# A change to a kernel

A Trainium2 kernel in Tile for eight cores. Each change is traced through the code before it is run; then its result is given, and at the end why.

## The inputs

From the reference program:

~~~python
D_MODEL = 1024
BATCH = 1
SEQ = 256
DEPTH = 2
N_A_LAYERS = DEPTH // 2
N_B_LAYERS = DEPTH - N_A_LAYERS
EPS = 1e-6
D_RNN = D_MODEL
RG_HEADS = 4
RG_BLOCK = D_RNN // RG_HEADS
CONV_W = 4
RG_C = 8.0
HEAD_DIM = 128
N_HEADS = D_MODEL // HEAD_DIM
D_ATT = N_HEADS * HEAD_DIM
MOBA_BLOCK = 256
MOBA_TOPK = 3
Q_CHUNK = 16
NEG_INF = -1e30
kernel_name = 'hawk_moba_yoco_hybrid'
_drawn_inputs = setup_float32
def setup_float32(seed: int = 0) -> dict:
    key = jax.random.key(0)
    ks = jax.random.split(key, 24)
    f32 = jnp.float32
    def nrm(k, shape, scale):
        return scale * jax.random.normal(k, shape, f32)
    a0 = jax.random.uniform(ks[12], (N_A_LAYERS, D_RNN), f32, 0.9, 0.999)
    s0 = a0 ** (1.0 / RG_C)
    return {
        'x': nrm(ks[0], (BATCH, SEQ, D_MODEL), 1.0),
        'c': nrm(ks[1], (BATCH, D_MODEL), 1.0),
        'mod_w': nrm(ks[2], (DEPTH, D_MODEL, 3 * D_MODEL), 0.5 * D_MODEL ** -0.5),
        'mod_b': nrm(ks[3], (DEPTH, 3 * D_MODEL), 0.02),
        'norm_g': 1.0 + nrm(ks[4], (DEPTH, D_MODEL), 0.02),
        'rg_w_in': nrm(ks[5], (N_A_LAYERS, D_MODEL, 2 * D_RNN), D_MODEL ** -0.5),
        'rg_conv_w': nrm(ks[6], (N_A_LAYERS, CONV_W, D_RNN), CONV_W ** -0.5),
        'rg_conv_b': nrm(ks[7], (N_A_LAYERS, D_RNN), 0.01),
        'rg_w_a': nrm(ks[8], (N_A_LAYERS, RG_HEADS, RG_BLOCK, RG_BLOCK), RG_BLOCK ** -0.5),
        'rg_b_a': nrm(ks[9], (N_A_LAYERS, D_RNN), 0.01),
        'rg_w_x': nrm(ks[10], (N_A_LAYERS, RG_HEADS, RG_BLOCK, RG_BLOCK), RG_BLOCK ** -0.5),
        'rg_b_x': nrm(ks[11], (N_A_LAYERS, D_RNN), 0.01),
        'rg_lambda': jnp.log(s0) - jnp.log1p(-s0),
        'rg_w_out': nrm(ks[13], (N_A_LAYERS, D_RNN, D_MODEL), D_RNN ** -0.5),
        'kv_norm_g': 1.0 + nrm(ks[14], (D_MODEL,), 0.02),
        'kv_mod_w': nrm(ks[15], (D_MODEL, 2 * D_MODEL), 0.5 * D_MODEL ** -0.5),
        'kv_mod_b': nrm(ks[16], (2 * D_MODEL,), 0.02),
        'w_kv': nrm(ks[17], (D_MODEL, 2 * D_ATT), D_MODEL ** -0.5),
        'att_w_in': nrm(ks[18], (N_B_LAYERS, D_MODEL, 2 * D_ATT), D_MODEL ** -0.5),
        'att_w_out': nrm(ks[19], (N_B_LAYERS, D_ATT, D_MODEL), D_ATT ** -0.5),
        'final_norm_g': 1.0 + nrm(ks[20], (D_MODEL,), 0.02),
    }
def setup_float32(seed=0):
    import zlib
    import numpy as np
    out = dict(_drawn_inputs(seed))
    spreads = {}
    factors = {'norm_g': 8.0,
     'rg_conv_b': 7.406,
     'rg_b_a': 8.0,
     'rg_b_x': 8.0,
     'kv_norm_g': 8.0,
     'kv_mod_b': 8.0,
     'final_norm_g': 2.957}
    for name, (base, spread) in spreads.items():
        noise = np.random.default_rng([zlib.crc32(name.encode()), seed]).standard_normal(out[name].shape)
        drawn = base * np.exp(spread * noise) if base else spread * noise
        out[name] = jnp.asarray(drawn.astype(out[name].dtype))
    for name, factor in factors.items():
        out[name] = (out[name] * factor).astype(out[name].dtype)
    return out
def setup_inputs():
    return {k: jnp.asarray(v).astype(jnp.bfloat16) for k, v in setup_float32(0).items()}
~~~

## The kernel

This version passes the check below.

~~~python
import concourse.bass as bass
from concourse import mybir
from concourse.libnrt import PhysicalAddress, get_dma_mask_from_physical, logical_to_physical_core_id
AF = mybir.ActivationFunctionType
ALU = mybir.AluOpType
AX = mybir.AxisListType
BF = mybir.dt.bfloat16
F32 = mybir.dt.float32
F16 = mybir.dt.float16
ALL = ("core_a", "core_b", "hbm")
G8 = [list(range(8))]
EPS = 1e-6
YS = 1.0 / 16
SC = 128.0 ** -0.5
def input_shard_spec():
    return {
        "c": (None, ALL),
        "mod_w": (None, ALL, None),
        "kv_mod_w": (ALL, None),
        "rg_conv_w": (None, None, ("core_a", "core_b")),
        "rg_conv_b": (None, ("core_a", "core_b")),
        "rg_w_a": (None, ("core_a", "core_b"), None, "hbm"),
        "rg_w_x": (None, ("core_a", "core_b"), None, "hbm"),
        "rg_b_a": (None, ALL),
        "rg_b_x": (None, ALL),
        "rg_lambda": (None, ALL),
        "rg_w_out": (None, None, ALL),
    }
def kernel(tc, ins, outs):
    nc = tc.nc
    with tc.tile_pool(name="sb", bufs=1) as sb, tc.tile_pool(
        name="ps", bufs=1, space=bass.MemoryType.PSUM
    ) as ps, tc.manual_schedule():
        _body(tc, nc, sb, ps, ins, outs)
def _body(tc, nc, sb, ps, ins, outs):
    V, S, P, T, Q = nc.vector, nc.scalar, nc.gpsimd, nc.tensor, nc.sync
    def st(name, shape, dt=BF):
        return sb.tile(list(shape), dt, name=name)
    def pt(name, shape, bank, dt=F32):
        return ps.tile(list(shape), dt, name=name, tag=f"b{bank}")
    def after(ins_, dep):
        tc.add_manual_dep(
            ins_.ins, dep.ins.name,
            mybir.DependencyInfo(mybir.DependencyClass.Sync, mybir.DependencyReason.DATA),
            reason="pace the loads",
        )
        return ins_
    cT = st("cT", [128, 1])
    wm0 = st("wm0", [128, 2048])
    xs = st("xs", [128, 2, 1024])
    prm = st("prm", [48, 128])
    prg = st("prg", [16, 128])
    prc = st("prc", [16, 128])
    prk = st("prk", [32, 128])
    wu = st("wu", [128, 8, 256])
    wg = st("wg", [128, 8, 128])
    wa = st("wa", [128, 2, 128])
    wx = st("wx", [128, 2, 128])
    wmr = st("wmr", [128, 6144])
    wo = st("wo", [128, 8, 128])
    wk = st("wk", [128, 4, 8, 128])
    w2 = st("w2", [128, 8, 1024])
    fg = st("fg", [128, 256])
    m0a = st("m0a", [128, 8, 16], F32)
    mra = st("mra", [128, 8, 40], F16)
    mga = st("mga", [128, 8, 8], F32)
    ya = [st(f"ya{h}", [128, 8, 128], F16) for h in range(2)]
    xa = st("xa", [128, 8, 2, 128], F16)
    sa = st("sa", [8, 2, 128])
    xr = st("xr", [128, 8, 32], F16)
    oa = st("oa", [128, 8, 32], F16)
    fa = [st(f"fa{h}", [128, 4, 256]) for h in range(2)]
    with tc.collective(
        replica_groups=G8,
        shared_outs=[t[:] for t in (m0a, mra, mga, ya[0], ya[1], xa, sa, xr, oa, *fa)],
        sems=13,
    ) as cc:
        _rest(**locals())
    outv = outs[0][0].rearrange("(h r s) (j c) -> h j s r c", h=2, s=32, j=4)
    for h in range(2):
        for j in range(4):
            (Q if j % 2 == 0 else S).dma_start(out=outv[h, j], in_=fa[h][32 * j : 32 * j + 32, :, :])
def _rest(tc, nc, sb, ps, ins, outs, V, S, P, T, Q, st, pt, after, cT, wm0, xs, prm, prg, prc, prk, wu, wg, wa, wx,
          wmr, wo, wk, w2, fg, m0a, mra, mga, ya, xa, sa, xr, oa, fa, cc):
    S.dma_start(out=cT[:], in_=ins["c"].rearrange("a p -> p a"))
    Q.dma_start(out=wm0[:], in_=ins["mod_w"][0, :, 0:2048])
    Q.dma_start(out=prm[0:48, :], in_=ins["mod_b"].rearrange("l (m p) -> (l m) p", p=128))
    xv = ins["x"][0].rearrange("(t p) d -> p t d", p=128)
    for t in range(2):
        Q.dma_start(out=xs[:, t, :], in_=xv[:, t, :])
    S.dma_start(out=prg[:], in_=ins["norm_g"].rearrange("l (m p) -> (l m) p", p=128))
    S.preload_act_table_set("natural_log_exp_and_others")
    wz = st("wz", [128, 512])
    V.memset(wz[:], 0.0)
    ones = st("ones", [128, 128])
    V.memset(ones[:], 1.0)
    inv = st("inv", [8, 128])
    V.memset(inv[:], 1.0 / 1024)
    epsc = st("epsc", [128, 1], F32)
    V.memset(epsc[:], EPS)
    us = st("us", [128, 2, 260], F16)
    V.memset(us[:, :, 0:3], 0.0)
    ident = st("ident", [128, 128])
    P.affine_select(
        out=ident[:], in_=ones[:], pattern=[[1, 128]], compare_op=ALU.is_equal,
        fill=0.0, base=0, channel_multiplier=-1,
    )
    rows = {}
    at = 0
    for name, ap in (
        ("conv_w", ins["rg_conv_w"][0].rearrange("j (h p) -> (j h) p", p=128)),
        ("conv_b", ins["rg_conv_b"].rearrange("a (h p) -> (a h) p", p=128)),
        ("lam", ins["rg_lambda"]),
        ("b_a", ins["rg_b_a"]),
        ("b_x", ins["rg_b_x"]),
    ):
        n = ap.shape[0]
        rows[name] = (at, at + n)
        P.dma_start(out=prc[at : at + n, :], in_=ap[:, :])
        at += n
    nprc = at
    mkq = st("mkq", [128, 128])
    P.affine_select(
        out=mkq[:], in_=wz[:, 0:128], pattern=[[-1, 128]], compare_op=ALU.is_ge,
        fill=-1e30, base=0, channel_multiplier=1,
    )
    misc = pt("misc", [128, 512], 4)
    def warm(n, bank, cols=256):
        spare = pt("spare", [128, 256], bank)
        for _ in range(n):
            T.matmul(spare[:, 0:cols], lhsT=wz[:, 0:128], rhs=wz[:, 0:cols], start=True, stop=True)
    pid = Q.partition_id()
    vpid = V.partition_id()
    w_in = ins["rg_w_in"][0].rearrange("(k p) c -> p k c", p=128)
    def load_u(k):
        return Q.dma_start(out=wu[:, k : k + 4, :], in_=w_in[:, k : k + 4, bass.ds((pid // 2) * 256, 256)])
    load_u(0)
    warm(14, 6)
    ce = st("ce", [128, 1], F32)
    V.tensor_scalar(ce[:], cT[:], -80.0, None, ALU.max)
    S.activation(ce[:], ce[:], AF.Exp, scale=-1.0)
    id8 = st("id8", [48, 48])
    V.tensor_scalar(id8[:], ident[0:48, 0:48], 0.125, None, ALU.mult)
    V.tensor_scalar(ce[:], ce[:], 1.0, None, ALU.add)
    V.reciprocal(ce[:], ce[:])
    cs = st("cs", [128, 1], F16)
    V.tensor_tensor(cs[:], ce[:], cT[:], ALU.mult)
    for h in range(2):
        V.memset(fa[h][:], 0.0)
    pr = st("pr", [128, 16], F32)
    ng = st("ng", [128, 16], F32)
    def par(name, a=0, b=None):
        lo, hi = rows[name]
        return pr[:, lo + a : (hi if b is None else lo + b)]
    if True:
        sems = list(cc.sems)
        def ag(dst, src, pat="R p f -> S p R f", **kw):
            sem = sems.pop(0)
            inc = cc.remote_dma_broadcast_einops(dst, src, remote_sem=sem, repeat=pat, **kw)
            cc.wait_inc(sem, inc, acquire=[dst])
        def a2a(dst, src):
            sem = sems.pop(0)
            inc = cc.remote_dma_broadcast_einops(
                dst[:], src.rearrange("p (S s) -> p S s", S=8), remote_sem=sem, rearrange="R p S s -> S p R s")
            cc.wait_inc(sem, inc, acquire=[dst[:]])
        def gather_rank0(dst, src):
            pair = [sems.pop(0), sems.pop(0)]
            for arm in tc.SwitchCoreId([mybir.EngineType.Pool], n=128):
                r, base = arm.logical % 8, arm.logical - arm.logical % 8
                to = PhysicalAddress.from_phys(logical_to_physical_core_id(base, arm.node_id_4), node_id=arm.node_id_4)
                masks = [
                    get_dma_mask_from_physical(logical_to_physical_core_id(base + i, arm.node_id_4), to.phys)
                    for i in range(8)
                ]
                cc.remote_dma(dst[r // 4][:, r % 4, :], src, remote_sem=pair[r // 4], pid=to.pnc, routing_id=to.rid,
                              dma_engine_mask=masks[r])
                if r == 0:
                    for h in range(2):
                        cc.wait_inc(pair[h], sum(m.bit_count() for m in masks[4 * h : 4 * h + 4]), acquire=[dst[h][:]])
        ngp = pt("ngp", [128, 16], 5)
        T.matmul(ngp[:], lhsT=prg[:], rhs=ident[0:16, 0:16], start=True, stop=True)
        V.tensor_copy(ng[:], ngp[:])
        T.matmul(misc[:, 128:144], lhsT=prm[0:48, :], rhs=id8[:, 0:16], start=True, stop=False)
        for m in range(16):
            mv = T.matmul(misc[:, 128 + m : 129 + m], lhsT=wm0[:, 128 * m : 128 * m + 128], rhs=cs[:], start=False, stop=(m == 15))
        m0s = st("m0s", [128, 16], F32)
        V.tensor_copy(m0s[:, 0:8], misc[:, 128:136])
        V.scalar_tensor_tensor(m0s[:, 8:16], misc[:, 136:144], 0.125, ng[:, 0:8], ALU.add, ALU.mult)
        ag(m0a[:], m0s[:])
        after(load_u(4), mv)
        Q.dma_start(out=wg[:], in_=w_in[:, :, bass.ds(pid * 128 + 1024, 128)])
        Q.dma_start(out=wa[:], in_=ins["rg_w_a"][0, 0].rearrange("(h p) c -> p h c", p=128))
        Q.dma_start(out=wx[:], in_=ins["rg_w_x"][0, 0].rearrange("(h p) c -> p h c", p=128))
        Q.dma_start(out=wmr[:, 0:1024], in_=ins["mod_w"][0, :, 2048:3072])
        Q.dma_start(out=wmr[:, 1024:3072], in_=ins["mod_w"][1, :, 0:2048])
        Q.dma_start(out=prk[0:16, :], in_=ins["kv_mod_b"].rearrange("(m p) -> m p", p=128))
        Q.dma_start(out=prk[16:24, :], in_=ins["kv_norm_g"].rearrange("(m p) -> m p", p=128))
        Q.dma_start(out=wmr[:, 3072:5120], in_=ins["kv_mod_w"][:, :])
        Q.dma_start(out=wo[:], in_=ins["rg_w_out"][0].rearrange("(p k) c -> p k c", k=8))
        w_qg = ins["att_w_in"][0].rearrange("(k p) (t c) -> p k t c", p=128, t=2)
        w_kv = ins["w_kv"].rearrange("(k p) (t c) -> p k t c", p=128, t=2)
        def load_k(i, a=0, b=8):
            src, t = ((w_qg, 0), (w_kv, 0), (w_kv, 1), (w_qg, 1))[i]
            return Q.dma_start(out=wk[:, i, a:b, :], in_=src[:, a:b, t, bass.ds(pid * 128, 128)])
        load_k(0)
        load_k(1)
        Q.dma_start(out=wmr[:, 5120:6144], in_=ins["mod_w"][1, :, 2048:3072])
        ss = st("ss", [128, 3], F32)
        sqj = st("sqj", [128, 2, 1024])
        S.activation(sqj[:, 0, :], xs[:, 0, :], AF.Square, accum_out=ss[:, 0:1])
        V.scalar_tensor_tensor(sqj[:, 1, 0:512], xs[:, 1, 0:512], 1.0, xs[:, 1, 0:512], ALU.mult, ALU.mult, accum_out=ss[:, 1:2])
        S.activation(sqj[:, 1, 512:1024], xs[:, 1, 512:1024], AF.Square, accum_out=ss[:, 2:3])
        xT = []
        for b in range(4):
            xT.append(pt(f"xT{b}", [128, 2, 256], b))
        for t in range(2):
            for k in range(8):
                T.matmul(xT[k // 2][:, k % 2, 128 * t : 128 * t + 128], lhsT=xs[:, t, 128 * k : 128 * k + 128],
                         rhs=ident[:], start=True, stop=True)
        prp = pt("prp", [128, 16], 7)
        T.matmul(prp[:, 0:nprc], lhsT=prc[0:nprc, :], rhs=ident[0:nprc, 0:nprc], start=True, stop=True)
        warm(2, 6)
        m0 = st("m0", [128, 16], F32)
        V.tensor_reduce(m0[:], m0a[:].rearrange("p r m -> p m r"), AX.X, ALU.add)
        mh = st("mh", [128, 8], F16)
        V.tensor_copy(mh[:], m0[:, 0:8])
        rs = st("rs", [128, 2], F32)
        dg = st("dg", [128, 2, 128], F16)
        hT = [st(f"hT{k}", [128, 256], F16) for k in range(8)]
        def scale_h(k, eng):
            src = xT[k // 2][:, k % 2, :]
            if eng is V:
                V.tensor_scalar(hT[k][:], src, m0[:, 8 + k : 9 + k], None, ALU.mult)
            else:
                S.activation(hT[k][:], src, AF.Copy, scale=m0[:, 8 + k : 9 + k])
        y_ = st("spy", [128, 2], F32)
        sp = st("sp", [128, 1], F32)
        dgc = st("dgc", [128, 8, 128])
        cw = st("cw", [128, 2], F32)
        rsb = st("rsb", [128, 256], F32)
        cb = st("cb", [128, 2], F32)
        hb = st("hb", [128, 2], F32)
        scale_h(0, V)
        scale_h(2, S)
        V.tensor_tensor(ss[:, 1:2], ss[:, 1:2], ss[:, 2:3], ALU.add)
        scale_h(1, V)
        scale_h(3, S)
        V.tensor_copy(pr[:, 0:nprc], prp[:, 0:nprc])
        scale_h(6, S)
        S.activation(rs[:], ss[:, 0:2], AF.Ln, scale=1.0 / 1024, bias=epsc[:])
        S.activation(rs[:], rs[:], AF.Exp, scale=-0.5)
        scale_h(4, V)
        V.tensor_scalar(y_[:, 0:1], par("lam"), -1.0, None, ALU.mult)
        scale_h(5, V)
        V.tensor_tensor(sp[:], y_[:, 0:1], par("lam"), ALU.min)
        scale_h(7, S)
        for t in range(2):
            V.tensor_scalar(dg[:, t, :], ident[:], rs[:, t : t + 1], None, ALU.mult)
        S.activation(sp[:], sp[:], AF.Exp)
        S.activation(sp[:], sp[:], AF.Ln, bias=1.0)
        for i in (1, 3, 5, 7):
            V.tensor_scalar(dgc[:, i, :], ident[:], par("conv_w", i, i + 1), None, ALU.mult)
        for i in (0, 2, 4):
            P.tensor_scalar(dgc[:, i, :], ident[:], par("conv_w", i, i + 1), None, ALU.mult)
        V.tensor_reduce(cw[:], pr[:, 0:8].rearrange("p (j h) -> p h j", h=2), AX.X, ALU.add)
        up = [pt("upA", [128, 256], 5), pt("upB", [128, 256], 6)]
        gp = pt("gp", [128, 256], 7)
        rsp = pt("rsp", [128, 256], 0)
        bup = misc[:, 160:162]
        def shift_u(ks):
            for h in range(2):
                for k in ks:
                    T.matmul(bup[:, h : h + 1], lhsT=wu[:, k, 128 * h : 128 * h + 128], rhs=mh[:, k : k + 1],
                             start=(k == 0 and h == 0), stop=(k == 7 and h == 1))
        shift_u(range(4))
        ORD = (0, 2, 1, 3, 6, 4, 7, 5)
        for k in ORD:
            if k == 5:
                for t in range(2):
                    T.matmul(rsp[:, 128 * t : 128 * t + 128], lhsT=ones[:], rhs=dg[:, t, :], start=True, stop=True)
            for h in range(2):
                T.matmul(up[h][:], lhsT=wu[:, k, 128 * h : 128 * h + 128], rhs=hT[k][:], start=(k == 0), stop=(k == 5))
        S.activation(rsb[:], rsp[:], AF.Copy)
        S.preload_act_table_set("exp_and_others")
        shift_u(range(4, 8))
        bgp = pt("bgp", [128, 1], 1)
        for k in range(8):
            T.matmul(bgp[:], lhsT=wg[:, k, :], rhs=mh[:, k : k + 1], start=(k == 0), stop=(k == 7))
        for k in range(4):
            T.matmul(gp[:], lhsT=wg[:, k, :], rhs=hT[k][:], start=(k == 0), stop=False)
        for h in (1, 0):
            V.tensor_tensor(us[:, h, 3:259], up[h][:], rsb[:], ALU.mult)
            V.tensor_scalar(us[:, h, 0:3], bup[:, h : h + 1].to_broadcast([128, 3]), -1.0, None, ALU.mult)
        for h in (1, 0):
            V.scalar_tensor_tensor(cb[:, h : h + 1], cw[:, h : h + 1], bup[:, h : h + 1], par("conv_b", h, h + 1),
                                   ALU.mult, ALU.add)
        uc = st("uc", [128, 2, 256], F16)
        V.tensor_scalar(dgc[:, 6, :], ident[:], par("conv_w", 6, 7), None, ALU.mult)
        cps = []
        for h in (1, 0):
            cp = pt(f"cp{h}", [128, 256], 2 + h)
            for j in range(4):
                T.matmul(cp[:], lhsT=dgc[:, 2 * j + h, :], rhs=us[:, h, j : j + 256], start=(j == 0), stop=(j == 3))
            cps.append(cp)
        S.activation(uc[:, 1, :], cps[0][:], AF.Identity, bias=cb[:, 1:2])
        V.tensor_scalar(uc[:, 0, :], cps[1][:], cb[:, 0:1], None, ALU.add)
        for k in range(4, 8):
            T.matmul(gp[:], lhsT=wg[:, k, :], rhs=hT[k][:], start=False, stop=(k == 7))
        rp = pt("rp", [128, 256], 5)
        ip = pt("ip", [128, 256], 6)
        T.matmul(rp[:], lhsT=wa[:, 1, :], rhs=uc[:, 1, :], start=True, stop=False)
        T.matmul(ip[:], lhsT=wx[:, 1, :], rhs=uc[:, 1, :], start=True, stop=False)
        T.matmul(rp[:], lhsT=wa[:, 0, :], rhs=uc[:, 0, :], start=False, stop=True)
        T.matmul(ip[:], lhsT=wx[:, 0, :], rhs=uc[:, 0, :], start=False, stop=True)
        gs_ = st("gs_", [128, 256], F32)
        bg = st("bg", [128, 2], F32)
        V.tensor_tensor(gs_[:], gp[:], rsb[:], ALU.mult)
        V.tensor_scalar(bg[:, 1:2], bgp[:], 0.5, None, ALU.mult)
        V.tensor_scalar(hb[:], pr[:, rows["b_a"][0] : rows["b_x"][1]], 0.5, None, ALU.mult)
        V.tensor_copy(bg[:, 0:1], bgp[:])
        V.tensor_scalar(y_[:, 1:2], y_[:, 0:1], 0.0, None, ALU.max)
        V.tensor_tensor(sp[:], sp[:], y_[:, 1:2], ALU.add)
        sp4 = st("sp4", [128, 1], F32)
        V.tensor_scalar(sp4[:], sp[:], -4.0, None, ALU.mult)
        tg = st("tg", [128, 256], F32)
        sg = st("sg", [128, 256], F32)
        tr = st("tr", [128, 256], F32)
        S.activation(tr[:], rp[:], AF.Tanh, scale=0.5, bias=hb[:, 0:1])
        ti = st("ti", [128, 256], F32)
        S.activation(ti[:], ip[:], AF.Tanh, scale=0.5, bias=hb[:, 1:2])
        S.activation(tg[:], gs_[:], AF.Tanh, scale=0.5, bias=bg[:, 1:2])
        aa = st("aa", [128, 256], F32)
        S.activation(aa[:], tr[:], AF.Exp, scale=sp4[:], bias=sp4[:])
        S.preload_act_table_set("sqrt_and_others")
        uo = st("uo", [128, 256], F32)
        V.scalar_tensor_tensor(
            uo[:], ti[:], 1.0, uc[:].rearrange("p h s -> p (h s)")[:, bass.ds((vpid % 2) * 256, 256)], ALU.add, ALU.mult
        )
        a2 = st("a2", [128, 256], F32)
        V.tensor_tensor(a2[:], aa[:], aa[:], ALU.mult)
        V.tensor_scalar(tg[:], tg[:], 1.0, None, ALU.add)
        V.scalar_tensor_tensor(sg[:], gs_[:], bg[:, 0:1], tg[:], ALU.add, ALU.mult)
        xo = st("xo", [128, 2, 128])
        V.tensor_copy(xo[:], xs[:, :, bass.ds(vpid * 128, 128)])
        sq = st("sq", [128, 256], F32)
        for h in range(2):
            sl = slice(128 * h, 128 * h + 128)
            S.activation(sq[:, sl], a2[:, sl], AF.Sqrt, scale=-1.0, bias=1.0)
        S.preload_act_table_set("natural_log_exp_and_others")
        warm(8, 7)
        pkp = pt("pkp", [128, 24], 2)
        T.matmul(pkp[:], lhsT=prk[0:24, :], rhs=ident[0:24, 0:24], start=True, stop=True)
        T.matmul(misc[:, 32:56], lhsT=prm[0:48, :], rhs=id8[:, 16:40], start=True, stop=False)
        T.matmul(misc[:, 56:72], lhsT=prk[0:16, :], rhs=id8[0:16, 0:16], start=False, stop=False)
        for m in range(40):
            T.matmul(misc[:, 32 + m : 33 + m], lhsT=wmr[:, 128 * m : 128 * m + 128], rhs=cs[:], start=False, stop=(m == 39))
        prkT = st("prkT", [128, 8], F32)
        V.tensor_copy(prkT[:], pkp[:, 16:24])
        mrs = st("mrs", [128, 40], F16)
        V.tensor_copy(mrs[:], misc[:, 32:72])
        V.scalar_tensor_tensor(mrs[:, 16:24], misc[:, 48:56], 0.125, ng[:, 8:16], ALU.add, ALU.mult)
        V.scalar_tensor_tensor(mrs[:, 32:40], misc[:, 64:72], 0.125, prkT[:], ALU.add, ALU.mult)
        ag(mra[:], mrs[:])
        bi = st("bi", [128, 256], F32)
        hs = st("hs", [128, 256], F32)
        ys = [st(f"ys{h}", [128, 128], F16) for h in range(2)]
        def y_half(h):
            sl = slice(128 * h, 128 * h + 128)
            V.tensor_tensor_scan(hs[:, sl], aa[:, sl], bi[:, sl], 0.0 if h == 0 else hs[:, 127:128], ALU.mult, ALU.add)
        def y_send(h):
            sl = slice(128 * h, 128 * h + 128)
            yi = V.scalar_tensor_tensor(ys[h][:], hs[:, sl], 0.5 * YS, sg[:, sl], ALU.mult, ALU.mult)
            ag(ya[h][:], ys[h][:], "R (a b) f -> S (R a) b f", sizes={"b": 8})
            return yi
        V.scalar_tensor_tensor(bi[:, 0:128], uo[:, 0:128], 0.5, sq[:, 0:128], ALU.mult, ALU.mult)
        y_half(0)
        V.scalar_tensor_tensor(bi[:, 128:256], uo[:, 128:256], 0.5, sq[:, 128:256], ALU.mult, ALU.mult)
        y_send(0)
        y_half(1)
        yi = y_send(1)
        after(load_k(2, 0, 4), yi)
        xop = pt("xop", [128, 256], 3)
        for t in range(2):
            T.matmul(xop[:, 128 * t : 128 * t + 128], lhsT=xo[:, t, :], rhs=ident[:], start=True, stop=True)
        xoT = st("xoT", [128, 256], F32)
        S.activation(xoT[:], xop[:], AF.Copy)
        mr = st("mr", [128, 40], F32)
        V.tensor_reduce(mr[:], mra[:].rearrange("p r m -> p m r"), AX.X, ALU.add)
        mrb = st("mrb", [128, 40], F16)
        V.tensor_copy(mrb[:], mr[:])
        g0 = st("g0", [128, 1], F32)
        V.tensor_scalar(g0[:], mr[:, bass.ds(vpid, 1)], 1.0 / YS, None, ALU.mult)
        wks = st("wks", [128, 4, 8, 128], F16)
        SCOL = (16, 32, 32, 16)
        HCOL = (8, 24, 24, 8)
        def prescale(eng, i, *ks_):
            for k in ks_:
                m_ = mr[:, SCOL[i] + k : SCOL[i] + k + 1]
                if eng is S:
                    S.activation(wks[:, i, k, :], wk[:, i, k, :], AF.Copy, scale=m_)
                else:
                    eng.tensor_scalar(wks[:, i, k, :], wk[:, i, k, :], m_, None, ALU.mult)
        brp = pt("brp", [128, 128], 7)
        br = st("br", [1, 128], F16)
        prescale(P, 1, 2, 5)
        prescale(S, 1, 1, 4, 6)
        prescale(S, 0, 1, 4, 6)
        prescale(V, 1, 0, 3, 7)
        warm(22, 7)
        x1p = [pt("x1pA", [128, 128], 0), pt("x1pB", [128, 128], 1)]
        x1 = st("x1", [128, 256], F16)
        x1q = st("x1q", [128, 256])
        sqs = st("sqs", [1, 256])
        sqp = pt("sqp", [128, 256], 6)
        for h in range(2):
            sl = slice(128 * h, 128 * h + 128)
            for k in range(8):
                T.matmul(x1p[h][:], lhsT=wo[:, k, :], rhs=ya[h][:, k, :], start=(k == 0), stop=(k == 7))
            V.scalar_tensor_tensor(x1[:, sl], x1p[h][:], g0[:], xoT[:, sl], ALU.mult, ALU.add)
            ag(xa[:, :, h, :], x1[:, sl])
        V.tensor_tensor(x1q[:], x1[:], x1[:], ALU.mult)
        prescale(V, 0, 0, 2, 3, 5, 7)
        sqi = T.matmul(sqp[0:1, :], lhsT=ones[:, 0:1], rhs=x1q[:], start=True, stop=True)
        S.activation(sqs[:], sqp[0:1, :], AF.Copy)
        ag(sa[:].rearrange("p h s -> p (h s)"), sqs[:], "R p f -> S (R p) f")
        a2a(xr, x1[:])
        for k in range(8):
            T.matmul(brp[0:1, :], lhsT=mrb[:, HCOL[0] + k : HCOL[0] + k + 1], rhs=wk[:, 0, k, :],
                     start=(k == 0), stop=(k == 7))
        S.activation(br[:], brp[0:1, :], AF.Copy)
        mgp = misc[:, 176:184]
        T.matmul(mgp, lhsT=prm[0:48, :], rhs=id8[:, 40:48], start=True, stop=False)
        for m in range(8):
            T.matmul(mgp[:, m : m + 1], lhsT=wmr[:, 5120 + 128 * m : 5248 + 128 * m], rhs=cs[:], start=False, stop=(m == 7))
        mgs = st("mgs", [128, 8], F32)
        V.tensor_copy(mgs[:], mgp)
        ag(mga[:], mgs[:])
        prescale(V, 2, 0, 1, 2, 3)
        sco = pt("sco", [128, 3, 128], 0)
        T.matmul(sco[:, 0, :], lhsT=ident[:], rhs=mkq[:], start=True, stop=False)
        T.matmul(sco[:, 2, :], lhsT=ident[:], rhs=mkq[:], start=False, stop=False)
        warm(4, 5)
        after(load_k(2, 4, 8), sqi)
        load_k(3)
        w2v = ins["att_w_out"][0].rearrange("(k p) c -> p k c", p=128)
        for k in (0, 2, 4, 6):
            Q.dma_start(out=w2[:, k : k + 2, :], in_=w2v[:, k : k + 2, :])
        for j in range(4):
            Q.dma_start(
                out=fg[32 * j : 32 * j + 32, :],
                in_=ins["final_norm_g"][256 * j : 256 * j + 256].unsqueeze(0).to_broadcast([32, 256]),
            )
        s1p = pt("s1p", [128, 256], 1)
        qp, kp, gp2 = pt("qp", [128, 256], 2), pt("kp", [128, 256], 3), pt("gp2", [128, 256], 5)
        vp = pt("vp", [128, 2, 128], 6)
        lnv = st("lnv", [128, 256], F32)
        r1b = st("r1b", [128, 256], F16)
        sd = st("sd", [1, 256], F16)
        qs, ks = st("qs", [128, 256], F16), st("ks", [128, 256], F16)
        vs = st("vs", [128, 2, 128], F16)
        g2 = st("g2", [128, 256], F32)
        rc = st("rc", [128, 2], F32)
        def xk(k):
            return xa[:, k, :, :].rearrange("p h s -> p (h s)")
        for i, dst in ((1, kp), (0, qp)):
            for k in range(8):
                T.matmul(dst[:, 0:128], lhsT=wks[:, i, k, :], rhs=xa[:, k, 0, :], start=(k == 0), stop=False)
        T.matmul(s1p[:], lhsT=inv[:], rhs=sa[:].rearrange("p h s -> p (h s)"), start=True, stop=True)
        for i, dst in ((1, kp), (0, qp)):
            for k in range(8):
                T.matmul(dst[:, 128:256], lhsT=wks[:, i, k, :], rhs=xa[:, k, 1, :], start=False, stop=(i == 1 and k == 7))
        S.activation(lnv[:], s1p[:], AF.Ln, bias=epsc[:])
        S.activation(r1b[:], lnv[:], AF.Exp, scale=-0.5)
        S.preload_act_table_set("exp_and_others")
        V.scalar_tensor_tensor(sd[:], s1p[0:1, :], EPS, r1b[0:1, :], ALU.add, ALU.mult)
        T.matmul(qp[:], lhsT=br[0:1, :], rhs=sd[:], start=False, stop=True)
        V.tensor_tensor(ks[:], kp[:], r1b[:], ALU.mult)
        V.scalar_tensor_tensor(qs[:], qp[:], SC, r1b[:], ALU.mult, ALU.mult)
        for t in range(2):
            T.matmul(misc[:, t : t + 1], lhsT=r1b[0:1, 128 * t : 128 * t + 128], rhs=ones[0:1, 0:1], start=True, stop=True)
        bcp = pt("bcp", [128, 2], 7)
        bc = st("bc", [128, 2], F32)
        def shift_c(i):
            for k in range(8):
                T.matmul(bcp[:, i - 2 : i - 1], lhsT=wk[:, i, k, :], rhs=mrb[:, HCOL[i] + k : HCOL[i] + k + 1],
                         start=(k == 0), stop=(k == 7))
        shift_c(2)
        prescale(S, 3, 1, 4, 6)
        prescale(V, 3, 0, 2, 3, 5, 7)
        T.matmul(sco[:, 1, :], lhsT=qs[:, 128:256], rhs=ks[:, 0:128], start=False, stop=False)
        T.matmul(sco[:, 2, :], lhsT=qs[:, 128:256], rhs=ks[:, 128:256], start=False, stop=False)
        T.matmul(sco[:, 0, :], lhsT=qs[:, 0:128], rhs=ks[:, 0:128], start=False, stop=True)
        for k in range(8):
            T.matmul(gp2[:], lhsT=wks[:, 3, k, :], rhs=xk(k), start=(k == 0), stop=(k == 7))
        shift_c(3)
        nm = st("nm", [128, 2], F32)
        ls = st("ls", [128, 2], F32)
        pe = st("pe", [128, 3, 128])
        V.tensor_reduce(nm[:, 1:2], sco[:, 1:3, :], AX.XY, ALU.max, negate=True)
        V.tensor_reduce(nm[:, 0:1], sco[:, 0, :], AX.X, ALU.max, negate=True)
        S.activation(pe[:, 1:3, :], sco[:, 1:3, :], AF.Exp, bias=nm[:, 1:2], accum_out=ls[:, 1:2])
        S.activation(pe[:, 0, :], sco[:, 0, :], AF.Exp, bias=nm[:, 0:1], accum_out=ls[:, 0:1])
        prescale(V, 2, 4, 5, 6, 7)
        V.tensor_copy(rc[:], misc[:, 0:2])
        tg2 = st("tg2", [128, 256], F32)
        bh = st("bh", [128, 1], F32)
        V.tensor_tensor(g2[:], gp2[:], r1b[:], ALU.mult)
        V.tensor_scalar(bh[:], bcp[:, 1:2], 0.5, None, ALU.mult)
        V.tensor_copy(bc[:], bcp[:])
        li = st("li", [128, 2], F32)
        dl = st("dl", [128, 2, 128])
        pT = st("pT", [128, 3, 128])
        pTp = [pt("pTp0", [128, 128], 0), pt("pTp1", [128, 2, 128], 1)]
        def vproj(t):
            for k in range(8):
                T.matmul(vp[:, t, :], lhsT=xa[:, k, t, :], rhs=wks[:, 2, k, :], start=(k == 0), stop=(k == 7))
        for t in (1, 0):
            V.reciprocal(li[:, t : t + 1], ls[:, t : t + 1])
            V.tensor_scalar(dl[:, t, :], ident[:], li[:, t : t + 1], None, ALU.mult)
        S.activation(tg2[:], g2[:], AF.Tanh, scale=0.5, bias=bh[:])
        gb2 = st("gb2", [128, 256], F32)
        V.tensor_scalar(gb2[:], g2[:], bc[:, 1:2], 0.5 * YS, ALU.add, ALU.mult)
        sg2 = st("sg2", [128, 256], F32)
        V.scalar_tensor_tensor(sg2[:], tg2[:], 1.0, gb2[:], ALU.add, ALU.mult)
        vproj(0)
        vproj(1)
        S.activation(vs[:, 0, :], vp[:, 0, :], AF.Copy, scale=rc[:, 0:1])
        for i in (1, 2):
            T.matmul(pTp[1][:, i - 1, :], lhsT=pe[:, i, :], rhs=dl[:, 1, :], start=True, stop=True)
        T.matmul(pTp[0][:], lhsT=pe[:, 0, :], rhs=dl[:, 0, :], start=True, stop=True)
        S.activation(vs[:, 1, :], vp[:, 1, :], AF.Copy, scale=rc[:, 1:2])
        V.tensor_copy(pT[:, 1:3, :], pTp[1][:])
        S.activation(pT[:, 0, :], pTp[0][:], AF.Copy)
        S.preload_act_table_set("natural_log_exp_and_others")
        op = pt("op", [128, 256], 2)
        T.matmul(op[:, 128:256], lhsT=vs[:, 0, :], rhs=pT[:, 1, :], start=True, stop=False)
        T.matmul(op[:, 128:256], lhsT=vs[:, 1, :], rhs=pT[:, 2, :], start=False, stop=False)
        T.matmul(op[:, 0:128], lhsT=vs[:, 0, :], rhs=pT[:, 0, :], start=False, stop=True)
        warm(8, 5)
        og = st("og", [128, 256], F16)
        V.scalar_tensor_tensor(og[:], op[:], bc[:, 0:1], sg2[:], ALU.add, ALU.mult)
        a2a(oa, og[:])
        mg = st("mg", [128, 8], F16)
        mgf = st("mgf", [128, 8], F32)
        V.tensor_reduce(mgf[:], mga[:].rearrange("p r m -> p m r"), AX.X, ALU.add)
        V.tensor_copy(mg[:], mgf[:])
        gbp = pt("gbp", [128, 256], 5)
        for j in range(4):
            for kk in range(2):
                c0 = 2 * j + kk
                T.matmul(gbp[32 * j : 32 * j + 32, 128 * kk : 128 * kk + 128],
                         lhsT=mg[:, c0 : c0 + 1].to_broadcast([128, 32]), rhs=ident[:], start=True, stop=True,
                         tile_position=(0, 32 * j))
        gb = st("gb", [128, 256], F32)
        S.activation(gb[:], gbp[:], AF.Copy, scale=1.0 / YS)
        xrp = pt("xrp", [128, 256], 6)
        for j in range(4):
            for kk in range(2):
                T.matmul(xrp[32 * j : 32 * j + 32, 128 * kk : 128 * kk + 128], lhsT=xr[:, 2 * j + kk, :], rhs=ident[:],
                         start=True, stop=True, tile_position=(0, 32 * j))
        xrs = st("xrs", [128, 256], F16)
        S.activation(xrs[:], xrp[:], AF.Copy)
        blk = st("blk", [128, 4, 32], F32)
        blk1 = st("blk1", [128, 32], F32)
        V.tensor_reduce(blk1[:], ident[:].rearrange("p (a c) -> p c a", a=4), AX.X, ALU.add)
        for a in range(4):
            V.tensor_copy(blk[:, a, :], blk1[:])
        fp = pt("fp", [128, 256], 7)
        for k in range(8):
            for j in range(4):
                T.matmul(fp[32 * j : 32 * j + 32, :], lhsT=oa[:, k, :], rhs=w2[:, k, 256 * j : 256 * j + 256],
                         start=(k == 0), stop=(k == 7), tile_position=(0, 32 * j))
        x2 = st("x2", [128, 256], F16)
        V.tensor_tensor(x2[:], fp[:], gb[:], ALU.mult)
        V.tensor_tensor(x2[:], x2[:], xrs[:], ALU.add)
        x2q = st("x2q", [128, 256])
        s2 = st("s2", [128, 1], F32)
        V.scalar_tensor_tensor(x2q[:], x2[:], 1.0, x2[:], ALU.mult, ALU.mult, accum_out=s2[:])
        T.matmul(misc[:, 200:201], lhsT=blk[:].rearrange("p a c -> p (a c)"), rhs=s2[:], start=True, stop=True)
        x2f = st("x2f", [128, 256], F16)
        V.tensor_tensor(x2f[:], x2[:], fg[:], ALU.mult)
        r2 = st("r2", [128, 1], F32)
        S.activation(r2[:], misc[:, 200:201], AF.Ln, scale=1.0 / 1024, bias=epsc[:])
        S.activation(r2[:], r2[:], AF.Exp, scale=-0.5)
        ob = st("ob", [128, 256])
        V.tensor_scalar(ob[:], x2f[:], r2[:], None, ALU.mult)
        gather_rank0(fa, ob[:])
~~~

## The check

Each version is built for the chip and then run in the instruction-level simulator with its race detector on. The run must end, and the outputs must be finite and agree with the reference within bounds. A version can fail by a data race, a semaphore race, a deadlock, NaN or inf, wrong values, a read of memory that it has not written, or a refusal by the build. The simulator fills memory that was never written with NaN and refuses most reads of bytes that still belong to an earlier tile. Tile gives a tile its slot at its first write; tiles of one tag take their slots in the order in which the code first writes them, while other ready work may be reordered; a deadlock over slots is found when the kernel is built.

## Change 1, to the kernel above

~~~diff
--- before.py
+++ after.py
@@ -1,6 +1,5 @@
 import concourse.bass as bass
 from concourse import mybir
-from concourse.libnrt import PhysicalAddress, get_dma_mask_from_physical, logical_to_physical_core_id
 AF = mybir.ActivationFunctionType
 ALU = mybir.AluOpType
 AX = mybir.AxisListType
@@ -69,22 +68,21 @@
     sa = st("sa", [8, 2, 128])
     xr = st("xr", [128, 8, 32], F16)
     oa = st("oa", [128, 8, 32], F16)
-    fa = [st(f"fa{h}", [128, 4, 256]) for h in range(2)]
+    fa = [st(f"fa{j}", [128, 2, 256]) for j in range(4)]
     with tc.collective(
         replica_groups=G8,
         shared_outs=[t[:] for t in (m0a, mra, mga, ya[0], ya[1], xa, sa, xr, oa, *fa)],
-        sems=13,
+        sems=14,
     ) as cc:
         _rest(**locals())
-    outv = outs[0][0].rearrange("(h r s) (j c) -> h j s r c", h=2, s=32, j=4)
-    for h in range(2):
-        for j in range(4):
-            (Q if j % 2 == 0 else S).dma_start(out=outv[h, j], in_=fa[h][32 * j : 32 * j + 32, :, :])
+    outv = outs[0][0].rearrange("(p b) (j c) -> j p b c", b=2, j=4)
+    for j in range(4):
+        (Q, S)[j % 2].dma_start(out=outv[j], in_=fa[j][:])
 def _rest(tc, nc, sb, ps, ins, outs, V, S, P, T, Q, st, pt, after, cT, wm0, xs, prm, prg, prc, prk, wu, wg, wa, wx,
           wmr, wo, wk, w2, fg, m0a, mra, mga, ya, xa, sa, xr, oa, fa, cc):
     S.dma_start(out=cT[:], in_=ins["c"].rearrange("a p -> p a"))
-    Q.dma_start(out=wm0[:], in_=ins["mod_w"][0, :, 0:2048])
-    Q.dma_start(out=prm[0:48, :], in_=ins["mod_b"].rearrange("l (m p) -> (l m) p", p=128))
+    for h in range(2):
+        Q.dma_start(out=wm0[:, 1024 * h : 1024 * h + 1024], in_=ins["mod_w"][0, :, 1024 * h : 1024 * h + 1024])
     xv = ins["x"][0].rearrange("(t p) d -> p t d", p=128)
     for t in range(2):
         Q.dma_start(out=xs[:, t, :], in_=xv[:, t, :])
@@ -105,6 +103,7 @@
         out=ident[:], in_=ones[:], pattern=[[1, 128]], compare_op=ALU.is_equal,
         fill=0.0, base=0, channel_multiplier=-1,
     )
+    P.dma_start(out=prm[0:48, :], in_=ins["mod_b"].rearrange("l (m p) -> (l m) p", p=128))
     rows = {}
     at = 0
     for name, ap in (
@@ -145,8 +144,6 @@
     V.reciprocal(ce[:], ce[:])
     cs = st("cs", [128, 1], F16)
     V.tensor_tensor(cs[:], ce[:], cT[:], ALU.mult)
-    for h in range(2):
-        V.memset(fa[h][:], 0.0)
     pr = st("pr", [128, 16], F32)
     ng = st("ng", [128, 16], F32)
     def par(name, a=0, b=None):
@@ -163,26 +160,12 @@
             inc = cc.remote_dma_broadcast_einops(
                 dst[:], src.rearrange("p (S s) -> p S s", S=8), remote_sem=sem, rearrange="R p S s -> S p R s")
             cc.wait_inc(sem, inc, acquire=[dst[:]])
-        def gather_rank0(dst, src):
-            pair = [sems.pop(0), sems.pop(0)]
-            for arm in tc.SwitchCoreId([mybir.EngineType.Pool], n=128):
-                r, base = arm.logical % 8, arm.logical - arm.logical % 8
-                to = PhysicalAddress.from_phys(logical_to_physical_core_id(base, arm.node_id_4), node_id=arm.node_id_4)
-                masks = [
-                    get_dma_mask_from_physical(logical_to_physical_core_id(base + i, arm.node_id_4), to.phys)
-                    for i in range(8)
-                ]
-                cc.remote_dma(dst[r // 4][:, r % 4, :], src, remote_sem=pair[r // 4], pid=to.pnc, routing_id=to.rid,
-                              dma_engine_mask=masks[r])
-                if r == 0:
-                    for h in range(2):
-                        cc.wait_inc(pair[h], sum(m.bit_count() for m in masks[4 * h : 4 * h + 4]), acquire=[dst[h][:]])
         ngp = pt("ngp", [128, 16], 5)
         T.matmul(ngp[:], lhsT=prg[:], rhs=ident[0:16, 0:16], start=True, stop=True)
         V.tensor_copy(ng[:], ngp[:])
-        T.matmul(misc[:, 128:144], lhsT=prm[0:48, :], rhs=id8[:, 0:16], start=True, stop=False)
         for m in range(16):
-            mv = T.matmul(misc[:, 128 + m : 129 + m], lhsT=wm0[:, 128 * m : 128 * m + 128], rhs=cs[:], start=False, stop=(m == 15))
+            mv = T.matmul(misc[:, 128 + m : 129 + m], lhsT=wm0[:, 128 * m : 128 * m + 128], rhs=cs[:], start=(m == 0), stop=False)
+        T.matmul(misc[:, 128:144], lhsT=prm[0:48, :], rhs=id8[:, 0:16], start=False, stop=True)
         m0s = st("m0s", [128, 16], F32)
         V.tensor_copy(m0s[:, 0:8], misc[:, 128:136])
         V.scalar_tensor_tensor(m0s[:, 8:16], misc[:, 136:144], 0.125, ng[:, 0:8], ALU.add, ALU.mult)
@@ -435,7 +418,7 @@
         mgs = st("mgs", [128, 8], F32)
         V.tensor_copy(mgs[:], mgp)
         ag(mga[:], mgs[:])
-        prescale(V, 2, 0, 1, 2, 3)
+        prescale(V, 2, 0, 1, 2, 3, 4, 5, 6, 7)
         sco = pt("sco", [128, 3, 128], 0)
         T.matmul(sco[:, 0, :], lhsT=ident[:], rhs=mkq[:], start=True, stop=False)
         T.matmul(sco[:, 2, :], lhsT=ident[:], rhs=mkq[:], start=False, stop=False)
@@ -486,11 +469,12 @@
                          start=(k == 0), stop=(k == 7))
         shift_c(2)
         prescale(S, 3, 1, 4, 6)
-        prescale(V, 3, 0, 2, 3, 5, 7)
+        prescale(P, 3, 2, 5, 7)
+        prescale(V, 3, 0, 3)
         T.matmul(sco[:, 1, :], lhsT=qs[:, 128:256], rhs=ks[:, 0:128], start=False, stop=False)
         T.matmul(sco[:, 2, :], lhsT=qs[:, 128:256], rhs=ks[:, 128:256], start=False, stop=False)
         T.matmul(sco[:, 0, :], lhsT=qs[:, 0:128], rhs=ks[:, 0:128], start=False, stop=True)
-        for k in range(8):
+        for k in (0, 3, 2, 1, 4, 5, 6, 7):
             T.matmul(gp2[:], lhsT=wks[:, 3, k, :], rhs=xk(k), start=(k == 0), stop=(k == 7))
         shift_c(3)
         nm = st("nm", [128, 2], F32)
@@ -500,7 +484,6 @@
         V.tensor_reduce(nm[:, 0:1], sco[:, 0, :], AX.X, ALU.max, negate=True)
         S.activation(pe[:, 1:3, :], sco[:, 1:3, :], AF.Exp, bias=nm[:, 1:2], accum_out=ls[:, 1:2])
         S.activation(pe[:, 0, :], sco[:, 0, :], AF.Exp, bias=nm[:, 0:1], accum_out=ls[:, 0:1])
-        prescale(V, 2, 4, 5, 6, 7)
         V.tensor_copy(rc[:], misc[:, 0:2])
         tg2 = st("tg2", [128, 256], F32)
         bh = st("bh", [128, 1], F32)
@@ -520,8 +503,6 @@
         S.activation(tg2[:], g2[:], AF.Tanh, scale=0.5, bias=bh[:])
         gb2 = st("gb2", [128, 256], F32)
         V.tensor_scalar(gb2[:], g2[:], bc[:, 1:2], 0.5 * YS, ALU.add, ALU.mult)
-        sg2 = st("sg2", [128, 256], F32)
-        V.scalar_tensor_tensor(sg2[:], tg2[:], 1.0, gb2[:], ALU.add, ALU.mult)
         vproj(0)
         vproj(1)
         S.activation(vs[:, 0, :], vp[:, 0, :], AF.Copy, scale=rc[:, 0:1])
@@ -530,6 +511,8 @@
         T.matmul(pTp[0][:], lhsT=pe[:, 0, :], rhs=dl[:, 0, :], start=True, stop=True)
         S.activation(vs[:, 1, :], vp[:, 1, :], AF.Copy, scale=rc[:, 1:2])
         V.tensor_copy(pT[:, 1:3, :], pTp[1][:])
+        sg2 = st("sg2", [128, 256], F32)
+        V.scalar_tensor_tensor(sg2[:], tg2[:], 1.0, gb2[:], ALU.add, ALU.mult)
         S.activation(pT[:, 0, :], pTp[0][:], AF.Copy)
         S.preload_act_table_set("natural_log_exp_and_others")
         op = pt("op", [128, 256], 2)
@@ -584,4 +567,5 @@
         S.activation(r2[:], r2[:], AF.Exp, scale=-0.5)
         ob = st("ob", [128, 256])
         V.tensor_scalar(ob[:], x2f[:], r2[:], None, ALU.mult)
-        gather_rank0(fa, ob[:])
+        for j in range(4):
+            ag(fa[j][:], ob[32 * j : 32 * j + 32, :], "R (a b) f -> S (R a) b f", sizes={"b": 2})
~~~

### Trace

1. The hunks in diff order.
 - The `PhysicalAddress` import goes.
 - `fa` changes from two `[128, 4, 256]` tiles to four `[128, 2, 256]` tiles; `sems` goes from 13 to 14; the output DMAs are rewritten.
 - `wm0` is loaded in two halves on `Q`.
 - `prm` moves to the `P` queue, after `ident`.
 - The memsets of `fa` and the helper `gather_rank0` go.
 - The bias matmul into `misc[:, 128:144]` (bank 4) moves from first to last in its group.
 - `prescale(V, 2, ...)` covers k = 0..7 at the early place, and the late call for 4..7 goes.
 - `prescale` of weight 3 is split between `P` and `V`, and the `gp2` loop is reordered.
 - `sg2` moves below the `pT[:, 1:3, :]` copy.
 - The final gather becomes four `ag` calls on 32-partition slices of `ob`.

2. Imports and removed helper. `PhysicalAddress`, `get_dma_mask_from_physical` and `logical_to_physical_core_id` are named only inside `gather_rank0`, which goes with them. The waits on `pair[h]` go too, together with the tiles they guarded. No name is left dangling.

3. Semaphore count. Pops in the new code: m0a, mra, ya0, ya1, xa0, xa1, sa, xr, mga, oa make 10, and four for `fa` make 14. `list(cc.sems)` is built from `sems=14`. The old code popped 10 + 2 = 12 of 13, so it had one spare under the plain reading that the list has `sems` entries. The printed lines reserve none, so 14 pops fit 14.

4. Final gather indices. `ob[32j:32j+32, :]` is `[32, 256]`. With b = 2, a = 16, and R = 8, so `(R a)` = 128 matches `fa[j]`. Row s = 2a + b of rank R lands at partition 16R + a, slot b. Its token is 32R + 2a + b = 2(16R + a) + b. `outv` maps row `(p b)` to 2p + b: for R = 0, s = 0 token 0; for R = 3, s = 5 partition 50, slot 1, token 101; for R = 7, s = 31 partition 127, slot 1, token 255. Column block j is the partition group 32j of `fp`, hence columns 256j onward. All eight ranks fill each `fa[j]` completely, so the removed memset leaves no byte unwritten. Both sides are bf16, and `acquire=[dst]` precedes the output DMA. The space is 4 × 1024 B against 2 × 2048 B, unchanged.

5. Loads. `wm0` halves h = 0, 1 cover columns 0:1024 and 1024:2048; matmul m = 7 ends at 1024 and m = 15 at 2048. `prm[0:48, :]` is written by a `P` DMA with no cast, traced before its first reader, the bias matmul. Its queue neighbours are the `affine_select` of `ident` and the `prc` loads, none of which waits on the tensor engine. `load_u(4)` waits for `mv`, whose operands `wm0` and `cs` do not need `load_u(4)`. No cycle appears.

6. Does the moved bias still accumulate in `misc`? Matmul m = 0 has `start=True`: it writes column 128 and clears the bits of the whole bank over all four quadrants. Matmuls m = 1, 8, 15 with `start=False` find columns 129, 136, 143 clear, overwrite them and set the bits. The bias matmul with `start=False` then finds all 16 bits set and adds. This follows the Trainium skill's page on PSUM, which says that a matmul without the first flag overwrites where the bit is clear and adds where it is set. No other group in bank 4 is open there. The reads by `m0s` follow the bias matmul as data dependencies. The sum is the same.

7. Weight 2 prescale. Does every k = 0..7 have its bytes at the new place? The call reads `wk[:, 2, k, :]` and writes `wks[:, 2, k, :]`. The loads of `wk[:, 2]` are `after(load_k(2, 0, 4), yi)`, which stands before, and `after(load_k(2, 4, 8), sqi)`. The second is printed after `prescale(V, 2, 0, 1, 2, 3, 4, 5, 6, 7)`, after the two `sco` mask matmuls and `warm(4, 5)`.
 - k = 0 and k = 3: written by the earlier load.
 - k = 4: reads `wk[:, 2, 4, :]`; so far only `load_k(0)`, `load_k(1)` and `load_k(2, 0, 4)` have been traced, and they write i = 0, i = 1 and i = 2 with k 0..3. None covers it.
 - k = 7: the same.

8. Can order save that read? Dependencies follow the code order of accesses, so the early read has no producer, and the later DMA into `wk[:, 2, 4:8, :]` becomes a write after that read: it must wait for the prescale. The real weights therefore cannot arrive first on any schedule. `wk` is one untagged tile with a single use of its slot, and no memset touches it. In the old code the call for 4..7 stood below the load, next to the `pe` exponentials; the diff removes that call.

9. What follows. The four vector instructions read 4 × 128 bf16 per partition that nothing has written. The simulator holds NaN there, so `wks[:, 2, 4:8, :]` would be NaN and `vproj` would carry it through `vp`, `vs`, `op`, `og` and the output. The first event is the read itself.

10. Weight 3. `load_k(3)` is traced well before. `P` takes k = 2, 5, 7, `S` takes 1, 4, 6, `V` takes 0, 3: eight in all. The `P` operands `wk`, `mr` and `wks` are all SBUF, so the ban on GpSimd in PSUM is not met. The `gp2` order 0, 3, 2, 1, 4, 5, 6, 7 starts at k = 0 and stops at k = 7, and each k appears once.

11. `sg2`. It reads `tg2` and `gb2`, both produced above, and is first read by `og` below. On `V` it now stands after the `pT[:, 1:3, :]` copy, whose inputs do not depend on `sg2`. No wait loop forms.

12. Weighing. The gather, the bias order and the weight 3 split hold. The read of `wk[:, 2, 4:8, :]` ahead of its only load is certain on every schedule. The forecast is a failure by reading unwritten memory; NaN in the outputs would be its consequence, a second way of reporting the same fault.

Verdict before the run: it reads memory that it has not written, or goes out of bounds (chance of passing: 3 in 100).

### Result

The version read memory that it had not written, or went out of bounds.

~~~text
concourse.bass_interp.WorkerFailure: Worker process crashed during simulation: 3 (exit code 1), 4 (exit code 1), 5 (exit code 1), 6 (exit code 1), 7 (exit code 1), 8 (exit code 1)
Worker 3 raised RuntimeError: Attempt to read data for sbuf tensor wk_115 (id: 19) accessed memory that's uninitialized
(The other workers' errors are in this exception's `raised`, and on stderr.)
~~~

## Trying a fix

Steps 7 and 8 found it: wk_115 is the tile wk, and worker 3's uninitialized read is likely prescale(V, 2, ...) at k 4 to 7. The repair must put load_k(2, 4, 8) above it; moving the load keeps the single early prescale.

~~~diff
--- before.py
+++ after.py
@@ -419,4 +419,5 @@
         V.tensor_copy(mgs[:], mgp)
         ag(mga[:], mgs[:])
+        after(load_k(2, 4, 8), sqi)
         prescale(V, 2, 0, 1, 2, 3, 4, 5, 6, 7)
         sco = pt("sco", [128, 3, 128], 0)
@@ -424,5 +425,4 @@
         T.matmul(sco[:, 2, :], lhsT=ident[:], rhs=mkq[:], start=False, stop=False)
         warm(4, 5)
-        after(load_k(2, 4, 8), sqi)
         load_k(3)
         w2v = ins["att_w_out"][0].rearrange("(k p) c -> p k c", p=128)
~~~

The load of wk[:, 2, 4:8, :] now comes first, so the prescale waits for it. The new wait closes no loop: the load waits for sqi, whose input x1q the vector engine writes before the prescale. The order on Q is unchanged, with load_k(3) still behind. The four last ag calls and their 14 semaphores were built but have not been run through, and they carry the remaining risk, which is small. Chance of passing: 90 in 100.

The patched version passed the check.

The run confirms the cure in the simulator; the patched version was not run on a chip. No hunk was tested alone. "their 14 semaphores" is loose: the last four `ag` calls pop 4, and 14 is the count of all pops. The whole change is kept, but the vector engine's later work now waits behind the second half's load. Calling `prescale` for k = 4..7 separately, further down, would also mend it.

## Why change 1 failed

Dependencies follow the code order of accesses, so a read is tied only to writes printed above it; the check supplies the NaN fill and refuses the unwritten read. Before the change the call stopped at k = 3, and the call for the other half stood below its load.

A chip's result would be harmed: it would multiply whatever those SBUF bytes held and carry it through `wks`, `vproj` and `og` to the output (not run).

The trace in hindsight. The forecast was right, and steps 7 and 8 decided it. Step 10 holds too: `load_k(3)` stands well before the weight 3 prescale that reads its bytes, in the failing version and in the patched version. Recounted, these numbers agree: 14 pops for 14 semaphores, eight weight 3 blocks, 4 × 1024 B for `fa`. Step 3 rests on a plain reading of `sems`, and step 9's path to NaN outputs was not reached, because the run stopped at the read. The patched version passed with the gather, the moved bias and `sg2` in it, so together they hold in the simulator.

To carry over. When a change moves or widens a read of a buffer loaded in parts, match each index it reads to a load or other write printed above it, since a load printed below becomes a write after that read.
